# A change to a kernel

A Trainium2 kernel in raw Bass. Each change is traced through the code before it is run; then its result is given, and at the end why.

## The inputs

From the reference program:

~~~python
D_MODEL = 1024
BATCH = 1
SEQ = 256
DEPTH = 1
MEM_LEN = 256
EPS = 1e-6
D_FF = 2816
FFN_RES_WEIGHT = 0.5
CONV_A_WIDTH = D_MODEL
CONV_A_K = 3
SSM_D_INNER = 2 * D_MODEL
SSM_HEAD_DIM = 64
SSM_HEADS = SSM_D_INNER // SSM_HEAD_DIM
SSM_GROUPS = 4
SSM_STATE = 128
SSM_CONV_K = 4
SSM_CHUNK = 128
SSM_CONV_CH = SSM_D_INNER + 2 * SSM_GROUPS * SSM_STATE
XATTN_HEADS = 4
XATTN_HEAD_DIM = D_MODEL // XATTN_HEADS
XATTN_SCALE = 1.0 / math.sqrt(XATTN_HEAD_DIM)
IN_SIZES = (CONV_A_WIDTH, CONV_A_WIDTH, CONV_A_WIDTH,
            SSM_D_INNER, SSM_CONV_CH, SSM_HEADS,
            D_MODEL, D_MODEL)
D_IN_PROJ = sum(IN_SIZES)
IN_SPLITS = tuple(int(v) for v in np.cumsum(IN_SIZES)[:-1])
DEPTH_2 = 2
N_A_LAYERS = DEPTH_2 // 2
N_B_LAYERS = DEPTH_2 - N_A_LAYERS
GDN_HEADS = 6
GDN_DK = 128
GDN_DV = 128
GDN_QK_W = GDN_HEADS * GDN_DK
GDN_V_W = GDN_HEADS * GDN_DV
CONV_K = 4
CHUNK = 64
SWA_HEADS = 12
SWA_KV_HEADS = 2
SWA_DH = 64
SWA_GROUP = SWA_HEADS // SWA_KV_HEADS
def setup_inputs(seed=0):
    out = dict(first_inputs(seed))
    for name, value in second_inputs(seed + 1).items():
        if name != "x":
            out[name + "_2"] = value
    return out
def setup_inputs(seed=0):
    import zlib
    import numpy as np
    out = dict(_drawn_inputs(seed))
    spreads = {}
    factors = {'ffn1_norm': 3.738,
     'ssm_conv_b': 3.065,
     'ssm_d': 6.445,
     'ssm_norm': 4.315,
     'xattn_norm': 8.0,
     'mem_norm': 8.0,
     'ffn2_norm': 6.115,
     'ln_mix_2': 3.074,
     'ln_ffn_2': 2.882,
     'ln_mem_2': 8.0,
     'gdn_norm_2': 5.333,
     'swa_sinks_2': 43.401,
     'ln_kv_2': 8.0}
    for name, (base, spread) in spreads.items():
        noise = np.random.default_rng([zlib.crc32(name.encode()), seed]).standard_normal(out[name].shape)
        drawn = base * np.exp(spread * noise) if base else spread * noise
        out[name] = jnp.asarray(drawn.astype(out[name].dtype))
    for name, factor in factors.items():
        out[name] = (out[name] * factor).astype(out[name].dtype)
    return out
~~~

## The kernel

This version passes the check below. Parts that the changes do not touch are left out, as marked.

~~~python
from contextlib import ExitStack
import numpy as np
import concourse.bass as bass
from concourse import mybir
F32 = mybir.dt.float32
F32R = mybir.dt.float32r
I32 = mybir.dt.int32
ALU = mybir.AluOpType
ACT = mybir.ActivationFunctionType
AX = mybir.AxisListType
P = 128
S = 256
# ... lines 13 to 33 left out
ORDER = [
# ... lines 35 to 39 left out
    ("mem2k", 2, "row"), ("mem2v", 2, "pair"), ("ba", 1, "row"), ("qkv", 9, "row"),
# ... lines 41 to 45 left out
KIND = {name: kind for name, _, kind in ORDER}
# ... lines 47 to 71 left out
HEADS = {"xatt": ["x"] * 4, "matt0": ["m"] * 4, "att2": ["m"] * 4 + ["s"] * 12}
PER = {"xatt": 1, "matt0": 2, "att2": 2}
HEAD0 = {"xatt": 0, "matt0": 4, "att2": 8}
OUT0 = {"xatt": 0, "matt0": 4, "att2": 6}
ATT2 = [("R", 0), ("R", 1), ("T", 0), ("T", 1), ("T", 2), ("R", 2), ("O", 0), ("T", 3), ("T", 4), ("O", 1), ("T", 5), ("T", 6),
        ("R", 3), ("O", 2), ("T", 7), ("T", 8), ("O", 3), ("T", 9), ("T", 10), ("O", 4), ("T", 11), ("T", 12), ("O", 5),
        ("T", 13), ("T", 14), ("O", 6), ("T", 15), ("O", 7)]
# ... lines 79 to 85 stand in the diff
U0 = {}
_u = 0
# ... lines 88 to 93 stand in the diff
_p = 0
for _name, _n in [(g, 8) for g in GAINS] + [
        ("conv_a", 24), ("ssm_conv", 96), ("ssm_conv_b", 24), ("ssm_d", 16), ("ssm_norm", 16),
        ("dt_bias", 1), ("a_log", 1), ("gdn_conv", 72), ("gdn_norm", 1), ("gdn_dt_bias", 1),
        ("gdn_a_log", 1), ("sinks", 12), ("inv_freq", 1), ("eps", 1)]:
    PC[_name] = _p
# ... lines 100 to 108 left out
for _i, _name in enumerate(NORM):
    STAT[_name] = _i + 1
TURN = {n: i for i, n in enumerate([n for n in NORM if n != "final"])}
SPL = {n: i for i, n in enumerate(["ffn0", "mix", "xattn", "ffn1", "mix_a", "ffn2", "kv", "mix_b", "ffn3"])}
# ... lines 113 to 117 left out
XN = {n: i for i, n in enumerate(["mix", "xattn", "mix_a", "kv", "out"])}
def build(nc, x_in, mem_in, mem2_in, pos_in, w_in, par_in, ident_in, ones_in, tri_in, lvl_in, rope_in,
          band_in, out):
    ctx = ExitStack()
    with ctx:
        at = [(nc.sbuf_base + 31) // 32 * 32]
        names = [0]
        def place(name, shape, dt, kb):
            names[0] += 1
            return nc.alloc_sbuf_tensor_at(f"{name}_{names[0]}", shape, dt, offset=at[0] + int(kb * 1024))
# ... lines 128 to 133 left out
        HB = 88
        h_hi = place("h_hi", [P, FT, S], F32R, HB)
        h_lo = place("h_lo", [P, FT, S], F32R, HB + 22)
        WB = HB + 44
        CB = WB + 68
        ident = place("ident", [P, P], F32, CB)
        ones = place("ones", [P, P], F32, CB + 0.5)
        tri = place("tri", [P, 384], F32, CB + 1)
# ... lines 142 to 169 left out
        x_dt = place("x_dt", [P, 4, 2, 512], F32, HB)
        cbm = place("cbm", [P, 4, 384], F32, HB + 16)
        bc = [place("bc", [P, 4, S], F32, WB + 16 + 4 * i) for i in range(2)]
        dec = [place("dec", [P, 4, 384], F32, kb_) for kb_ in (HB + 38, WB + 56, WB + 62)]
# ... lines 174 to 183 left out
        qkv = place("qkv", [P, 18, S], F32, WB)
# ... lines 185 to 188 left out
        lt = place("lt", [P, 6, 384], F32, WB + 38)
        a_t = place("a_t", [P, 6, 384], F32, WB + 47)
        kb = place("kb", [P, 6, S], F32, HB + 12)
        l2sq = [place("l2sq", [P, 2, S], F32, WB + 20 + 2 * i) for i in range(4)]
        grow = [place("grow", [P, S], F32, HB + i) for i in range(7)]
        lrow = place("lrow", [P, S], F32, HB + 8)
        brow = place("brow", [P, S], F32, HB + 9)
        pick = place("pick", [P, 6, P], F32, HB + 18)
        ones_at = place("ones_at", [P, 76], F32, CB + 7.3125)
        ostat = place("ostat", [P, 3, 12], F32, CB + 7.625)
        iX = place("iX", [P, GS, P], F32, HB)
        iY = place("iY", [P, GS, P], F32, HB + 6)
        iQ = place("iQ", [P, GS, P], F32, HB + 12)
        iE = [place("iE", [P, GS, P], F32, HB + 18 + 6 * i) for i in range(2)]
        gdec = place("gdec", [P, 6, 384], F32, HB + 24)
        lvl = place("lvl", [P, 7, P], F32, HB + 33)
        vb = place("vb", [P, 2, 6, P], F32, HB + 37)
        vn = [place("vn", [P, 6, P], F32, HB + 18 + 3 * i) for i in range(2)]
        r1 = place("r1", [P, 6, P], F32, HB + 12)
        og = place("og", [P, 4, 3, P], F32, HB)
        osq = [place("osq", [P, 3, P], F32, HB + 15 + 1.5 * i) for i in range(2)]
        kz = place("kz", [P, 2, 2, S], F32, HB + 8)
        vz = place("vz", [P, 2, 2, 2, P], F32, HB + 12)
        mkz = place("mkz", [P, 4, S], F32, HB + 16)
        mvz = place("mvz", [P, 2, 4, P], F32, HB + 30)
# ... lines 214 to 223 left out
        bank = [ctx.enter_context(nc.psum_tensor(f"bank{i}", [P, 2, S], F32)) for i in range(8)]
# ... lines 225 to 235 left out
        unit_done, unit_free = sem("unit_done"), sem("unit_free")
        s0_done, acc_part, x_up, x_turned, x_in_done = sem("s0_done"), sem("acc_part"), sem("x_up"), sem("x_turned"), sem("x_in_done")
        n_sq, n_sd, n_rs, n_xn, n_t, n_hi, n_lo = [sem(f"norm_{s}") for s in ("sq", "sd", "rs", "xn", "t", "hi", "lo")]
        m_sq, m_sum, m_sd, m_rs, m_t, mem_hi, mem_lo = [sem(f"mem_{s}") for s in ("sq", "sum", "sd", "rs", "t", "hi", "lo")]
        for s in ("loaded_x0", "loaded_x1", "loaded_par", "loaded_const", "loaded_mem", "loaded_mem2", "loaded_lvl", "loaded_pos", "loaded_band",
                  "ffn_act", "ffn_t", "ffn_hi", "ffn_lo", "short_act", "short_cv", "conv_tap", "conv_first", "conv_act", "short_hi",
# ... lines 242 to 248 stand in the diff
        W = sems
        def bank_of(u):
            return bank[5 + u % 3]
        def done(stage, n=None):
            return P0[stage] + 2 * (NUM[stage] if n is None else n)
        def x_at(name, s):
            change = NORM[name][0]
            k = UPDATES.index(change)
            return 4 * k + (4 if s else 3 if KIND.get(change) == "proj" else 2)
        def stat_of(name, what):
            o = 6 * (STAT[name] % 2) + 2 * ("sum", "root", "rstd").index(what)
# ... lines 260 to 276 left out
        def att2_unit(what, i):
            return U0["att2"] + ATT2.index((what, i))
# ... lines 279 to 281 left out
        ROW_STEPS = ["alog", "abs", "exp", "one", "ln", "den", "rec", "ratio", "log1p", "tiny", "sum", "dt", "la", "ones", "scan"]
        GDN_STEPS = ["zero", "bias"] + ROW_STEPS + ["bexp", "bone", "brec"]
        def chain(eng, s, steps, name, make):
            i = steps.index(name)
# ... lines 286 to 288 left out
        def unit_of(stage, what, i):
            n = att_seq(len(HEADS[stage]), PER[stage]).index((what, i))
# ... lines 291 to 302 left out
        def flat(b):
            return b[:].rearrange("p a c -> p (a c)")
        def quads(b, n=4):
            return b[:].rearrange("p a (k c) -> p (a k) c", k=2)[:, 0:n, :]
# ... lines 307 to 310 left out
        def _(sp):
            for q, (c, h) in enumerate(PIECES):
# ... lines 313 to 321 left out
        @block.gpsimd
        def _(pool):
            def lows(a, n):
                for q in range(a, n):
                    pool.wait_ge(hi_made, q + 1)
# ... lines 327 to 332 stand in the diff
                for c in range(2):
                    nc.gpsimd.tensor_tensor(iE[i % 2][:, 6 * c:6 * c + 6, :], lt[:, :, 256 * c:256 * c + P],
                                            lvl[:, i:i + 1, :].to_broadcast([P, 6, P]), ALU.mult).then_inc(W["lev_p"], 1)
            level(1)
            for li, lev in enumerate(LEVELS[:-1]):
                if li < 4:
                    lows(P0["wo0"] + li, P0["wo0"] + li + 1)
                pool.wait_ge(unit_done, U0[f"inv{lev}"] + 3)
                level(li + 2)
            lows(P0["wo0"] + 4, NPIECE)
        @block.tensor
        def _(pe):
            mm = nc.tensor.matmul
            def row_stage(name, hi, lo, ready=None, tiles=2, sub=None, halves=(0, 1)):
                j0, n = sub or (0, NUM[name])
                for j in range(j0, j0 + n):
# ... lines 349 to 351 left out
                    elif G0[name] + j > 3:
                        pe.wait_ge(row_free, G0[name] + j - 3)
                    for h in halves:
                        q = P0[name] + 2 * j + h
                        pe.wait_ge(split_done, q + 1)
                        for t in range(tiles):
                            for k in range(4):
                                if ready and j == j0 and t == 0:
                                    ready(4 * h + k)
                                a = slice(k * S + t * P, k * S + t * P + P)
# ... lines 362 to 497 left out
            def start_unit(u):
                if u >= 3:
                    pe.wait_ge(unit_free, u - 2)
                return bank_of(u)
# ... lines 502 to 534 left out
            def attention(stage, q_of, k_of, v_of, probs, pt):
                heads, per, h0 = HEADS[stage], PER[stage], HEAD0[stage]
                def scores(i):
                    b = bank[i % 4]
                    if i >= 4:
                        pe.wait_ge(W["at_exp"], h0 + i - 3)
                    kind = heads[i]
# ... lines 542 to 554 left out
                for what, i in att_seq(len(heads), per):
                    b = start_unit(unit_of(stage, what, i))
                    if what == "T":
                        pe.wait_ge(W["at_p"], h0 + i + 1)
# ... lines 559 to 587 left out
            def x_turn(i):
                pe.wait_ge(W["conv_act"], 2 * i + 2)
# ... lines 590 to 635 left out
            pe.wait_ge(W["conv_act"], 12)
# ... lines 637 to 690 left out
            def gain_and_mem2():
                for n in range(2):
                    b = start_unit(U0["gfin"] + n)
                    pe.wait_ge(W["gain_diag"], 1)
                    for k in range(4):
                        m = mm(quads(b)[:, k, :], ones[:], gdiag[:, 4 * n + k, :], start=k == 0, stop=k == 3, skip_group_check=True)
                    m.then_inc(unit_done, 1)
                mem_sum(1, sq_main, bank[NB])
                pe.wait_ge(unit_free, U0["bacols"])
# ... lines 700 to 707 left out
            pe.wait_ge(W["picks"], 2)
            for j in range(9):
                row_stage("qkv", u_hi, u_lo, sub=(j, 1))
                if 2 <= j < 8:
                    n = j - 2
                    pe.wait_ge(W["gl_sq"], n + 1)
                    for t in range(2):
                        r = 2 * n + t + (26 if n >= 3 else 0)
                        m = mm(bank[NB][0:38, 0, :], ones_at[:, 37 - r:75 - r], l2sq[n % 4][:, t, :], start=r == 0, stop=r == 37)
                    m.then_inc(W["gl_sum"], 1)
# ... lines 718 to 724 stand in the diff
            pe.wait_ge(W["g_step"], len(GDN_STEPS))
            for c in range(2):
                m = nc.tensor.transpose(b[:, 0, 64 * c:64 * c + 38], grow[6][0:38, c * P:c * P + P], ident[0:38, 0:38])
            m.then_inc(unit_done, 1)
            pe.wait_ge(W["picks"], 3)
            spread("gc", 0, grow[6])
            spread("gc", 1, grow[6])
            row_stage("mq0", u_hi, u_lo, halves=(0,))
            pe.wait_ge(W["gl_rs"], 2)
            spread("gc", 2, grow[6])
            spread("kb", 0, brow)
            row_stage("mq0", u_hi, u_lo, halves=(1,))
            spread("kb", 1, brow)
            spread("kb", 2, brow)
            spread("kn", 0, lrow)
            def gate(j, h):
                g = G0["gz"] + j
# ... lines 742 to 778 stand in the diff
            pe.wait_ge(row_free, G0["gz"] + 2)
            for li, lev in enumerate(LEVELS):
                last = li == len(LEVELS) - 1
                for n in range(3):
                    b = start_unit(U0[f"inv{lev}"] + n)
                    pe.wait_ge(unit_free, U0[f"inv{lev}"] + n - 2)
                    pe.wait_ge(W["lev_p"], 2 * li + 2)
# ... lines 786 to 795 stand in the diff
                        if not last:
                            mm(b[:, s // 2, o], iY[:, 4 * n + s, :], iQ[:, 4 * n + s, :], start=True, stop=True)
# ... lines 798 to 803 stand in the diff
                    bb = b[:].rearrange("p a (k c) -> p (a k) c", k=2)
                    for h in range(3):
                        m = fn(bb[:, h, :], 3 * n + h)
                    m.then_inc(unit_done, 1)
            memory = attention("matt0", lambda i: [mq[64 * (i % 2):64 * (i % 2) + 64, i // 2, :]],
# ... lines 809 to 811 left out
            six("v0", lambda o, h: mm(o, iY[:, h, :], vb[:, 0, h, :], start=True, stop=True))
            gate(2, 0)
            next(memory)
            pe.wait_ge(unit_free, U0["v0"] + 2)
            six("lv", lambda o, h: mm(o, lt[:, h, P:S], vn[0][:, h, :], start=True, stop=True))
            gate(2, 1)
            next(memory)
            pe.wait_ge(unit_free, U0["lv"] + 2)
            six("v1", lambda o, h: mm(o, iY[:, 6 + h, :], r1[:, h, :], start=True, stop=True))
# ... lines 821 to 823 left out
            for n in range(4):
                b = start_unit(U0["o"] + n)
                c, g = n // 2, n % 2
                for t in range(3):
                    h = 3 * g + t
                    m = mm(quads(b)[:, t, :], a_t[:, h, c * P:c * P + P], vn[0][:, h, :], start=True, stop=c == 0)
                    if c:
                        m = mm(quads(b)[:, t, :], a_t[:, h, S:384], vn[1][:, h, :], start=False, stop=True)
# ... lines 832 to 837 left out
            for n in range(4):
# ... lines 839 to 842 left out
                for t in range(3):
                    m = nc.tensor.transpose(quads(b)[:, t, :], og[:, n, t, :], ident[:])
# ... lines 845 to 893 left out
            def heads_out(o):
                b = start_unit(att2_unit("O", o))
                pe.wait_ge(unit_free, att2_unit("T", 2 * o + 1) + 1)
                for t in range(2):
                    h = 2 * o + t
                    for mc in range(2):
                        p0 = P if h >= 4 and mc else 0
# ... lines 901 to 960 left out
        def _(act):
# ... lines 962 to 1020 left out
            def ffn(f, early, before_down=None):
                name, norm = f"ffn{f}_up", f"ffn{f}"
                def gate(j, s):
                    r = 2 * j + s
                    if s:
                        act.wait_ge(piece_done, done(name, 2 * j + 2))
                    else:
                        act.wait_ge(s0_done, S0[name] + j + 1)
                    if j >= 2:
                        act.wait_ge(row_free, G0[name] + 2 * (j - 2) + s + 1)
                    fn(act_g[j % 2][:, s, :], bank[FB[r % 3]][:, 0, :], ACT.Silu,
                       scale=stat_of(norm, "rstd")[:, s:s + 1]).then_inc(W["ffn_act"], 1)
# ... lines 1033 to 1050 left out
            def attention(stage, scale, probs):
                heads, per, h0 = HEADS[stage], PER[stage], HEAD0[stage]
# ... lines 1053 to 1061 left out
                for i, kind in enumerate(heads):
                    act.wait_ge(W["at_max"], h0 + i + 1)
# ... lines 1064 to 1099 left out
            for p in range(2):
                a = P0["gate_a"] + 4 * p
                after(a + 1)
                for s in range(2):
# ... lines 1104 to 1107 left out
                    fn(y_a[:, s, 512 * p:512 * p + 512], flat(bank[(G0["gate_a"] + 2 * p + s) % 4]), ACT.Sigmoid).then_inc(row_free, 1)
# ... lines 1109 to 1124 left out
            def conv(stage, wname, bname, dst, k, n, then=lambda j: None):
# ... lines 1126 to 1136 left out
                def second(j):
                    act.wait_ge(row_free, G0[stage] + j + 1)
                    fn(dst[:, 2 * j:2 * j + 2, :], dst[:, 2 * j:2 * j + 2, :], ACT.Silu).then_inc(W["conv_act"], 1)
# ... lines 1140 to 1158 left out
            def evict(name, p, dst, what):
                for s in range(2):
# ... lines 1161 to 1164 left out
                    fn(dst[:, s, 512 * p:512 * p + 512], flat(bank[(G0[name] + 2 * p + s) % 4]), what).then_inc(row_free, 1)
            def bc_load(hg):
# ... lines 1167 to 1169 left out
                act.dma_start(bc[hg % 2][:].rearrange("p h s -> p (h s)"), src.to_broadcast([P, 4 * S])).then_inc(W[f"bc_landed{hg % 2}"], 16)
# ... lines 1171 to 1175 left out
            def y_square(g):
                for c in range(2):
                    i = 2 * g + c
                    act.wait_ge(W["y_gated"], i + 1)
                    fn(flat(y_bank(g, c)), z[:, c, 512 * g:512 * g + 512], ACT.Square, accum_out=ostat[:, 0, i:i + 1]).then_inc(W["g_sq"], 1)
# ... lines 1181 to 1238 left out
            def merged_hi(s):
                for d in range(2):
                    i = 2 * s + d
                    act.wait_ge(W["mg_t"], i + 1)
                    fn(four(u_hi, d, s), quads(bank[4 + i]), ACT.Copy).then_inc(W["m_hi"], 1)
# ... lines 1244 to 1270 left out
            def mem2_norm():
                mem_squares(1, sq_main)
                for n in range(2):
                    act.wait_ge(unit_done, U0["gfin"] + n + 1)
                    fn(gfin[:, 512 * n:512 * n + 512], flat(bank_of(U0["gfin"] + n)), ACT.Copy, scale=float(P)).then_inc(unit_free, 1)
# ... lines 1276 to 1296 left out
            def l2(j):
# ... lines 1298 to 1305 left out
                if 0 <= n < 6:
                    if n >= 4:
                        act.wait_ge(W["gl_sum"], n - 3)
                    act.wait_ge(W["conv_act"], 12 + n + 1)
                    fn(l2sq[n % 4][:], qkv[:, 2 * n:2 * n + 2, :], ACT.Square).then_inc(W["gl_sq"], 1)
                if j == 7:
                    act.wait_ge(W["gl_sum"], 6)
                    fn(lrow[0:38, :], bank[NB][0:38, 0, :], ACT.Sqrt, bias=col("eps", 0, 0, 38)).then_inc(W["gl_root"], 1)
# ... lines 1314 to 1318 left out
            def gate(j):
                act.wait_ge(piece_done, done("gz", j + 1))
                fn(gz[:, :, S * j:S * j + S], bank[(G0["gz"] + j) % 4 if j < 2 else NB][:], ACT.Silu).then_inc(row_free, 1)
            for n in range(3):
                act.wait_ge(W["gseg"], n + 1)
                fn(gdec[:, 2 * n:2 * n + 2, :], gdec[:, 2 * n:2 * n + 2, :], ACT.Exp).then_inc(W["gexp"], 1)
# ... lines 1325 to 1328 left out
            for li, lev in enumerate(LEVELS):
                for n in range(3):
                    u = U0[f"inv{lev}"] + n
                    act.wait_ge(unit_done, u + 1)
                    if li:
                        act.wait_ge(W["s_step"], 3 * (li - 1) + n + 1)
                    fn(iQ[:, 4 * n:4 * n + 4, :], bank_of(u)[:].rearrange("p a (k c) -> p (a k) c", k=2), ACT.Copy).then_inc(W["lev_q"], 1)
# ... lines 1336 to 1338 left out
            def o_square(n):
# ... lines 1340 to 1342 left out
                fn(osq[n % 2][:], quads(bank_of(U0["o"] + n), 3), ACT.Square).then_inc(W["go_sq"], 1)
# ... lines 1344 to 1355 left out
            for n in range(4):
                u, c, g = U0["on"] + n, n // 2, n % 2
                act.wait_ge(unit_done, u + 1)
                fn(u_hi[:, 3 * g:3 * g + 3, c * P:c * P + P], quads(bank_of(u), 3), ACT.Identity, scale=col("gdn_norm")).then_inc(W["go_hi"], 1)
# ... lines 1360 to 1397 left out
            def out_hi(o):
                u = att2_unit("O", o)
                act.wait_ge(unit_done, u + 1)
                fn(h_hi[:, out_tile("att2", o), :], bank_of(u)[:, 0, :], ACT.Copy).then_inc(W["at_hi"], 1)
# ... lines 1402 to 1440 left out
        def _(dve):
# ... lines 1442 to 1448 left out
            def lo_part(name, s, gain, hi=u_hi, lo=u_lo, turn=None):
                turn = turn or name
                a = slice(s * P, s * P + P)
                for kt in range(KT):
                    if kt % 4 == 0:
                        dve.wait_ge(n_hi, 16 * SPL[name] + 8 * s + kt + 4)
                    v.scalar_tensor_tensor(out=lo[:, kt, a], in0=turned(turn, s, kt), scalar=col(gain, kt), in1=hi[:, kt, a].bitcast(F32),
                                           op0=ALU.mult, op1=ALU.subtract).then_inc(n_lo, 1)
# ... lines 1457 to 1471 left out
            def hid_lo(f, j):
                dve.wait_ge(W["ffn_hi"], 11 * f + j + 1)
                a = slice(2 * j, 2 * j + 2)
                v.tensor_tensor(h_lo[:, a, :], bank[TB][:], h_hi[:, a, :].bitcast(F32), ALU.subtract).then_inc(W["ffn_lo"], 1)
# ... lines 1476 to 1535 left out
                do("la", lambda: v.tensor_scalar(q[1], q[dt], r[5][0:n, 0:1], -1.0, ALU.mult, ALU.mult))
# ... lines 1537 to 1541 left out
            def mem_norm(k, gain, sq, r, hi, lo):
# ... lines 1543 to 1551 left out
                for q in range(4):
                    dve.wait_ge(mem_hi, 4 * k + q + 1)
                    a = slice(2 * q, 2 * q + 2)
                    v.tensor_tensor(lo[:, a, :], sq[:, a, :], hi[:, a, :].bitcast(F32), ALU.subtract).then_inc(mem_lo, 1)
# ... lines 1556 to 1560 left out
            def attention(stage, scale, probs, pt):
                heads, per, h0 = HEADS[stage], PER[stage], HEAD0[stage]
                seq = att_seq(len(heads), per)
                def row_max(i):
                    dve.wait_ge(W["at_score"], h0 + i + 1)
                    v.tensor_reduce(stat(0, i), bank[i % 4][:], AX.X, ALU.max).then_inc(W["at_row"], 1)
                    dve.wait_ge(W["at_row"], h0 + i + 1)
# ... lines 1568 to 1571 left out
                def normalise(i):
                    p = probs[i % 4]
                    dve.wait_ge(W["at_exp"], h0 + i + 1)
# ... lines 1575 to 1580 left out
                def evacuate(n):
# ... lines 1582 to 1587 left out
                    else:
# ... lines 1589 to 1594 left out
                        v.tensor_tensor(lo, o, hi.bitcast(F32), ALU.subtract).then_inc(unit_free, 1)
# ... lines 1596 to 1612 left out
            for kt in range(KT):
                dve.wait_ge(n_hi, 2 * kt + 2)
                v.scalar_tensor_tensor(out=u_lo[:, kt, :], in0=xf[:, kt, :], scalar=col("ffn1_norm", kt), in1=u_hi[:, kt, :].bitcast(F32),
                                       op0=ALU.mult, op1=ALU.subtract).then_inc(n_lo, 2)
            dve.wait_ge(W["loaded_const"], 48)
            for s in range(2):
                for d in range(2):
                    dve.wait_ge(x_turned, 2 * s + d + 1)
                    v.tensor_copy(x[:, s, 512 * d:512 * d + 512], flat(bank[4 + 2 * s + d])).then_inc(x_in_done, 1)
# ... lines 1622 to 1648 left out
            for j in range(4):
# ... lines 1650 to 1653 left out
                v.tensor_tensor(h_lo[:, a, :], cc[:, a, :], h_hi[:, a, :].bitcast(F32), ALU.subtract).then_inc(W["short_lo"], 1)
            for p in range(2):
                for s in range(2):
# ... lines 1657 to 1661 left out
                    v.tensor_tensor(y_a[:, s, a], y_a[:, s, a], flat(bank[(G0["short_out"] + 2 * p + s) % 4]), ALU.mult).then_inc(row_free, 1)
# ... lines 1663 to 1667 left out
            def beside(j):
# ... lines 1669 to 1671 left out
                if j == 6:
                    u = U0["cols"]
                    dve.wait_ge(unit_done, u + 1)
                    v.tensor_copy(cols[:].rearrange("p a h -> p (a h)"), bank_of(u)[:, 0, 0:P]).then_inc(unit_free, 1)
                    dve.wait_ge(unit_free, u + 1)
                if 7 <= j < 11:
                    i = j - 7
                    for c in range(2):
                        u = U0["xn"] + 2 * i + c
                        dve.wait_ge(unit_done, u + 1)
                        v.tensor_tensor(x_dt[:, i, c, :].rearrange("p (h c) -> p h c", c=64),
                                        flat(bank_of(u)).rearrange("p (h c) -> p h c", c=64),
                                        cols[:, c, 8 * i:8 * i + 8].unsqueeze(2).to_broadcast([P, 8, 64]), ALU.mult).then_inc(unit_free, 1)
            cnt = taps("xbc", "ssm_conv", xbc, 4, 12, 0, beside)
            for g in range(4):
                u = U0["cb"] + g
                dve.wait_ge(unit_done, u + 1)
                v.tensor_tensor(cbm[:, g, :], flat(bank_of(u))[:, 0:384], tri[:], ALU.mult).then_inc(unit_free, 1)
# ... lines 1690 to 1698 left out
            def y_gate(g):
                dve.wait_ge(W["y_mm"], 2 * g + 2)
                a = slice(512 * g, 512 * g + 512)
                for c in range(2):
                    v.tensor_tensor(z[:, c, a], z[:, c, a], flat(y_bank(g, c)), ALU.mult).then_inc(W["y_gated"], 1)
# ... lines 1704 to 1720 left out
            for hg in range(NHG):
# ... lines 1722 to 1727 left out
                v.tensor_tensor(dec[hg % 3][:], dec[hg % 3][:], cbm[:, hg // 2:hg // 2 + 1, :].to_broadcast([P, 4, 384]), ALU.mult).then_inc(W["decay"], 1)
# ... lines 1729 to 1749 left out
            def merged_lo(i):
                s, d = i // 2, i % 2
                dve.wait_ge(W["m_hi"], i + 1)
                v.tensor_tensor(four(u_lo, d, s), quads(bank[4 + i]), four(u_hi, d, s).bitcast(F32), ALU.subtract).then_inc(W["m_lo"], 1)
# ... lines 1754 to 1768 left out
            def values(p):
                for s in range(2):
                    if s:
                        dve.wait_ge(piece_done, P0["mem_v"] + 4 * p + 4)
                    else:
                        dve.wait_ge(s0_done, S0["mem_v"] + p + 1)
                    v.tensor_copy(v_n[:, s, 512 * p:512 * p + 512], flat(bank[(G0["mem_v"] + 2 * p + s) % 4])).then_inc(row_free, 1)
# ... lines 1776 to 1798 left out
            dve.wait_ge(unit_free, U0["bacols"])
            dve.wait_ge(x_up, 4 * UPDATES.index("final"))
# ... lines 1801 to 1821 left out
            chain(dve, W["g_step"], GDN_STEPS, "bias",
# ... lines 1823 to 1825 left out
            v.memset(ones_at[:], 0.0).then_inc(W["picks"], 1)
            dve.wait_ge(W["picks"], 1)
            v.memset(ones_at[:, 37:38], 1.0).then_inc(W["picks"], 1)
            for p0 in (0, 32):
                m = v.tensor_copy(pick[p0:p0 + 6, :, :], ident[p0:p0 + 6, p0:p0 + 6].unsqueeze(2).to_broadcast([6, 6, P]))
            m.then_inc(W["picks"], 1)
            gates = row_chain(W["g_step"], GDN_STEPS, grow, 6, 3, 6)
            SHARE = [1, 1, 3, 3, 4]
            def beside(j):
# ... lines 1835 to 1837 left out
                if j == 5:
                    chain(dve, W["g_step"], GDN_STEPS, "bone", lambda: v.tensor_scalar(grow[5][32:38, :], grow[6][32:38, :], 1.0, None, ALU.add))
                    chain(dve, W["g_step"], GDN_STEPS, "brec", lambda: v.reciprocal(grow[6][32:38, :], grow[5][32:38, :]))
                if j == 7:
                    dve.wait_ge(W["gl_root"], 1)
                    v.reciprocal(lrow[0:38, :], lrow[0:38, :]).then_inc(W["gl_rs"], 1)
                    dve.wait_ge(W["gl_rs"], 1)
                    v.tensor_tensor(brow[32:38, :], lrow[32:38, :], grow[6][32:38, :], ALU.mult).then_inc(W["gl_rs"], 1)
            taps("qkv", "gdn_conv", qkv, 4, 9, cnt, beside)
            u = U0["bacols"]
            dve.wait_ge(unit_done, u + 1)
            cf = cols[:].rearrange("p a h -> p (a h)")
            v.tensor_copy(cf[:, 0:P].rearrange("p (k c) -> p k c", c=64)[:, :, 0:38],
                          bank_of(u)[:, 0, 0:P].rearrange("p (k c) -> p k c", c=64)[:, :, 0:38]).then_inc(unit_free, 1)
            dve.wait_ge(unit_free, U0["bacols"] + 1)
            for n in range(3):
                u = U0["gc"] + n
                b = bank_of(u)
                dve.wait_ge(unit_done, u + 1)
                for t in range(2):
                    hh = 2 * n + t
                    v.tensor_scalar(gdec[:, hh, 0:S], b[:, t, :], cf[:, hh:hh + 1], 0.0, ALU.subtract, ALU.min)
                    m = v.tensor_scalar(gdec[:, hh, S:384], b[:, t, P:S], cf[:, 64 + hh:65 + hh], 0.0, ALU.subtract, ALU.min)
                m.then_inc(W["gseg"], 1)
                dve.wait_ge(W["gseg"], n + 1)
                dve.sem_inc(unit_free, 1)
# ... lines 1864 to 1905 stand in the diff
                v.tensor_copy(iX[:, 4 * n:4 * n + 4, :], quads(bank_of(u))).then_inc(unit_free, 1)
# ... lines 1907 to 1912 stand in the diff
                    if not last:
                        v.tensor_tensor(iX[:, a, :], iX[:, a, :], quads(bank_of(u0 + n)), ALU.subtract).then_inc(unit_free, 1)
                        v.tensor_tensor(iY[:, a, :], iY[:, a, :], quads(bank[n]), ALU.subtract).then_inc(W["lev_x"], 1)
                    else:
                        v.tensor_tensor(iY[:, a, :], iY[:, a, :], quads(bank[n]), ALU.subtract).then_inc(unit_free, 1)
# ... lines 1918 to 1920 left out
            for n in range(2):
                u = U0["v0"] + n
                dve.wait_ge(unit_done, u + 1)
                v.tensor_copy(vn[0][:, 3 * n:3 * n + 3, :], quads(bank_of(u), 3)).then_inc(unit_free, 1)
            next(memory)
            for n in range(2):
                u = U0["lv"] + n
                dve.wait_ge(unit_done, u + 1)
                v.tensor_tensor(r1[:, 3 * n:3 * n + 3, :], vb[:, 1, 3 * n:3 * n + 3, :], quads(bank_of(u), 3), ALU.subtract).then_inc(unit_free, 1)
            next(memory)
            for n in range(2):
                u = U0["v1"] + n
                dve.wait_ge(unit_done, u + 1)
                v.tensor_copy(vn[1][:, 3 * n:3 * n + 3, :], quads(bank_of(u), 3)).then_inc(unit_free, 1)
            next(memory)
            next(memory)
            def o_sum(n):
                dve.wait_ge(W["go_sq"], n + 1)
                v.tensor_reduce(ostat[:, 0, 3 * n:3 * n + 3], osq[n % 2][:], AX.X, ALU.add).then_inc(W["go_sum"], 1)
            def o_gated(n):
# ... lines 1941 to 1947 left out
                for t in range(3):
                    h = 3 * g + t
                    m = v.scalar_tensor_tensor(out=og[:, n, t, :], in0=quads(bank_of(u))[:, t, :], scalar=r[:, t:t + 1],
# ... lines 1951 to 1961 left out
            for n in range(4):
# ... lines 1963 to 1965 left out
                v.scalar_tensor_tensor(out=u_lo[:, 3 * g:3 * g + 3, a], in0=quads(bank_of(u), 3), scalar=col("gdn_norm"),
                                       in1=u_hi[:, 3 * g:3 * g + 3, a].bitcast(F32), op0=ALU.mult, op1=ALU.subtract).then_inc(unit_free, 1)
# ... lines 1968 to 2017 left out
            def rope(n):
# ... lines 2019 to 2022 left out
                v.tensor_tensor(rtmp[0][:], b[:], cs[:, 0:1, :].to_broadcast([P, 2, S]), ALU.mult).then_inc(W["rope_cs"], 1)
                v.tensor_tensor(rtmp[1][:], b[:], cs[:, 1:2, :].to_broadcast([P, 2, S]), ALU.mult).then_inc(W["rope_cs"], 1)
# ... lines 2025 to 2045 left out
            def turned_out(n):
                u = att2_unit("R", n)
                dve.wait_ge(unit_done, u + 1)
                if n == 0:
                    v.tensor_copy(kz[0:64, 0, :, :], bank_of(u)[0:64])
                    v.tensor_copy(kz[64:P, 1, :, :], bank_of(u)[64:P]).then_inc(unit_free, 1)
                else:
                    v.tensor_copy(q2[:, 2 * n - 2:2 * n, :], bank_of(u)[:]).then_inc(unit_free, 1)
            def probs_out(i):
# ... lines 2055 to 2057 left out
                v.tensor_copy(flat(pt_s[i % 4])[:, 0:n], flat(bank_of(u))[:, 0:n]).then_inc(unit_free, 1)
            def out_lo(o):
                u, t = att2_unit("O", o), out_tile("att2", o)
                dve.wait_ge(W["at_hi"], OUT0["att2"] + o + 1)
                v.tensor_tensor(h_lo[:, t, :], bank_of(u)[:, 0, :], h_hi[:, t, :].bitcast(F32), ALU.subtract).then_inc(unit_free, 1)
# ... lines 2063 to 2065 left out
            v.tensor_copy(ident_r[:], ident[:]).then_inc(W["band_up"], 1)
# ... lines 2067 to 2110 left out
def _constants():
    i = np.arange(P)
    tri = np.zeros((P, 384), np.float32)
    keep = (i[None, :] >= i[:, None]).astype(np.float32)
    tri[:, 0:P], tri[:, P:2 * P], tri[:, 2 * P:] = keep, 1.0, keep
    lvl = np.zeros((P, 7, P), np.float32)
# ... lines 2117 to 2132 left out
    return np.eye(P, dtype=np.float32), np.full((P, P), 1.0 / P, np.float32), tri, lvl, rot, inv, band
# ... lines 2134 to 2147 left out
def kernel(**inputs):
# ... lines 2149 to 2151 left out
    ident, ones, tri, lvl, rot, inv, band = _constants()
# ... lines 2153 to 2206 left out
~~~

## The check

Each version is built for the chip and then run in the instruction-level simulator with its race detector on. The run must end, and the outputs must be finite and agree with the reference within bounds. A version can fail by a data race, a semaphore race, a deadlock, NaN or inf, wrong values, a read of memory that it has not written, or a refusal by the build. The simulator fills memory that was never written with NaN and refuses most reads of bytes that still belong to an earlier tile.

## Change 1, to the kernel above

~~~diff
--- before.py
+++ after.py
@@ -79,7 +79,7 @@
 GS = 12
 LEVELS = [2, 4, 8, 16, 32, 64]
 SMALL = [("cols", 1), ("xn", 8), ("cb", 4), ("xatt", 8), ("gfin", 2),
-         ("bacols", 1), ("gc", 3), ("kb", 3), ("kn", 3), ("qn", 3), ("vb", 4), ("la", 12), ("x0", 3)]
+         ("bacols", 1), ("gc", 3), ("kb", 3), ("kn", 3), ("la", 6), ("x0", 3)]
 SMALL += [(f"inv{b}", 3) for b in LEVELS]
 SMALL += [("v0", 2), ("matt0_a", 1), ("lv", 2), ("matt0_b", 1), ("v1", 2), ("matt0_c", 2), ("o", 4), ("matt0_d", 2), ("on", 4),
           ("att2", 28)]
@@ -88,6 +88,10 @@
 for _name, _n in SMALL:
     U0[_name] = _u
     _u += _n
+EXTRA = [("qn", 0), ("qn", 1), ("qn", 2), ("vb", 0), ("vb", 1), ("vb", 2), ("vb", 3), ("at", 0), ("at", 1), ("at", 2), ("at", 3),
+         ("at", 4), ("at", 5)]
+EXTRA_AT = {lev: EXTRA[3 + 2 * i:5 + 2 * i] for i, lev in enumerate(LEVELS)}
+EXTRA_BANK = [3, 4, 2] + [4 - i % 2 for i in range(10)]
 GAINS = ["ffn1_norm", "mix_norm", "mem_norm", "xattn_norm", "ffn2_norm", "ln_mem_2", "final_norm",
          "ln_mix_a", "ln_ffn_a", "ln_kv_2", "ln_mix_b", "ln_ffn_b", "ln_final_2"]
 PC = {}
@@ -242,7 +246,7 @@
                   "short_lo", "row_step", "scratch", "bc_landed0", "bc_landed1", "seg", "seg_exp", "decay", "x_d", "y_mm", "y_gated",
                   "g_sq", "g_sd", "g_rs", "g_n", "y_t", "y_hi", "y_lo", "mg_part", "merged", "mg_t", "m_hi", "m_lo", "at_score",
                   "at_max", "at_row", "at_exp", "at_den", "at_p", "at_hi", "sink_up", "band_up", "at_rec", "rope_cs", "zeroed", "mem_heads", "s_step", "gl_sq", "gl_sum",
-                  "gl_root", "gl_rs", "picks", "g_step", "gseg", "gexp", "gdecay", "lev_e", "lev_p", "lev_q", "lev_x", "go_sq",
+                  "gl_root", "gl_rs", "picks", "g_step", "gseg", "ex_done", "ex_free", "gexp", "gdecay", "lev_e", "lev_p", "lev_q", "lev_x", "go_sq",
                   "go_sum", "go_root", "go_rs", "go_hi", "rope_tab", "rope_sin", "rope_t", "gain_diag", "out_made",
                   "out_done"):
             sem(s)
@@ -327,6 +331,10 @@
                     nc.gpsimd.tensor_tensor(w_lo[:, q % RAW, :], raw[:, q % RAW, :],
                                             w_hi[:, q % HI, :].bitcast(F32), ALU.subtract).then_inc(split_done, 1)
             lows(0, P0["wo0"])
+            for n in range(3):
+                pool.wait_ge(W["gexp"], n + 1)
+                nc.gpsimd.tensor_tensor(gdec[:, 2 * n:2 * n + 2, :], gdec[:, 2 * n:2 * n + 2, :],
+                                        tri[:].unsqueeze(1).to_broadcast([P, 2, 384]), ALU.mult).then_inc(W["gdecay"], 1)
             pool.wait_ge(W["loaded_lvl"], 16)
             pool.wait_ge(unit_free, U0["x0"])
             def level(i):
@@ -718,7 +726,7 @@
             def spread(stage, n, rows_):
                 b = start_unit(U0[stage] + n)
                 for t in range(2):
-                    p0 = 0 if stage in ("gc", "qn") else 32
+                    p0 = 0 if stage == "gc" else 32
                     m = mm(b[:, t, :], pick[p0:p0 + 6, 2 * n + t, :], rows_[p0:p0 + 6, :], start=True, stop=True)
                 m.then_inc(unit_done, 1)
             b = start_unit(U0["bacols"])
@@ -742,37 +750,42 @@
                 if h == 0:
                     pe.wait_ge(row_free, g - 3)
                 nat_piece("gz", j, h, bank[g % 4 if j < 2 else NB], u_hi, u_lo)
+            def extra(kind, n):
+                e = EXTRA.index((kind, n))
+                b = bank[EXTRA_BANK[e]]
+                if e >= 3:
+                    pe.wait_ge(W["ex_free"], e - 1)
+                if kind == "qn":
+                    for t in range(2):
+                        m = mm(b[:, t, :], pick[0:6, 2 * n + t, :], lrow[0:6, :], start=True, stop=True)
+                elif kind == "vb":
+                    c, h0 = n // 2, 3 * (n % 2)
+                    for h in range(3):
+                        m = nc.tensor.transpose(quads(b)[:, h, :], qkv[:, 12 + h0 + h, c * P:c * P + P], ident[:])
+                else:
+                    pe.wait_ge(W["ex_free"], 3)
+                    mm(b[:, 0, :], qkv[:, 6 + n, 0:P], qkv[:, n, :], start=True, stop=True)
+                    m = mm(b[:, 1, 0:P], qkv[:, 6 + n, P:S], qkv[:, n, P:S], start=True, stop=True)
+                m.then_inc(W["ex_done"], 1)
             gate(0, 0)
             spread("kn", 1, lrow)
             spread("kn", 2, lrow)
-            spread("qn", 0, lrow)
+            for h in range(6):
+                if h == 2:
+                    for n in range(3):
+                        extra("qn", n)
+                b = start_unit(U0["la"] + h)
+                if h == 0:
+                    pe.wait_ge(unit_free, U0["la"])
+                mm(b[:, 0, :], qkv[:, 6 + h, 0:P], kb[:, h, :], start=True, stop=True)
+                mm(b[:, 1, 0:P], qkv[:, 6 + h, P:S], kb[:, h, P:S], start=True, stop=True).then_inc(unit_done, 1)
             gate(0, 1)
-            spread("qn", 1, lrow)
-            spread("qn", 2, lrow)
-            def values(n):
-                c, h0 = n // 2, 3 * (n % 2)
-                b = start_unit(U0["vb"] + n)
-                for h in range(3):
-                    m = nc.tensor.transpose(quads(b)[:, h, :], qkv[:, 12 + h0 + h, c * P:c * P + P], ident[:])
-                m.then_inc(unit_done, 1)
-            pe.wait_ge(W["conv_act"], 21)
-            values(0)
             gate(1, 0)
-            values(1)
-            values(2)
-            values(3)
-            gate(1, 1)
-            for n in range(12):
-                h = n // 2
-                b = start_unit(U0["la"] + n)
-                if n == 0:
-                    pe.wait_ge(unit_free, U0["vb"])
-                r = kb[:, h] if n % 2 == 0 else qkv[:, h]
-                mm(b[:, 0, :], qkv[:, 6 + h, 0:P], r, start=True, stop=True)
-                mm(b[:, 1, 0:P], qkv[:, 6 + h, P:S], r[:, P:S], start=True, stop=True).then_inc(unit_done, 1)
             for n in range(3):
+                if n == 1:
+                    gate(1, 1)
                 b = start_unit(U0["x0"] + n)
-                pe.wait_ge(W["lev_x"], 1)
+                pe.wait_ge(W["lev_x"], 2 if n else 1)
                 for s in range(4):
                     m = nc.tensor.transpose(b[:, s // 2, s % 2 * P:s % 2 * P + P], iY[:, 4 * n + s, :], ident[:])
                 m.then_inc(unit_done, 1)
@@ -786,10 +799,16 @@
                     for s in range(4):
                         m = mm(b[:, s // 2, s % 2 * P:s % 2 * P + P], iE[(li + 1) % 2][:, 4 * n + s, :], iX[:, 4 * n + s, :], start=True, stop=True)
                     m.then_inc(unit_done, 1)
+                for kind, n in EXTRA_AT[lev]:
+                    if kind == "vb":
+                        pe.wait_ge(W["conv_act"], 21)
+                    extra(kind, n)
+                if li == 0:
+                    pe.wait_ge(W["ex_free"], 3)
                 for n in range(3):
                     pe.wait_ge(W["lev_q"], 3 * li + n + 1)
                     if li:
-                        pe.wait_ge(W["lev_x"], 1 + 3 * (li - 1) + n + 1)
+                        pe.wait_ge(W["lev_x"], 2 + 3 * (li - 1) + n + 1)
                     b, b2 = bank_of(U0[f"inv{lev}"] + n), bank[n]
                     for s in range(4):
                         o = slice(s % 2 * P, s % 2 * P + P)
@@ -798,6 +817,7 @@
                         m = mm(b2[:, s // 2, o], iQ[:, 4 * n + s, :], iY[:, 4 * n + s, :], start=True, stop=True)
                     m.then_inc(W["s_step"], 1)
             pe.wait_ge(unit_free, U0["v0"])
+            pe.wait_ge(W["ex_free"], len(EXTRA))
             def six(stage, fn):
                 for n in range(2):
                     b = start_unit(U0[stage] + n)
@@ -1864,42 +1884,45 @@
             def scaled(stage, n):
                 u = U0[stage] + n
                 dve.wait_ge(unit_done, u + 1)
-                a = slice(2 * n, 2 * n + 2) if stage == "qn" else slice(6 + 2 * n, 8 + 2 * n)
+                a = slice(6 + 2 * n, 8 + 2 * n)
                 if stage == "kb":
                     v.tensor_tensor(kb[:, 2 * n:2 * n + 2, :], qkv[:, a, :], bank_of(u)[:], ALU.mult).then_inc(unit_free, 1)
                 else:
-                    v.scalar_tensor_tensor(out=qkv[:, a, :], in0=bank_of(u)[:], scalar=float(P) ** -0.5 if stage == "qn" else 1.0,
-                                           in1=qkv[:, a, :], op0=ALU.mult, op1=ALU.mult).then_inc(unit_free, 1)
+                    v.tensor_tensor(qkv[:, a, :], bank_of(u)[:], qkv[:, a, :], ALU.mult).then_inc(unit_free, 1)
             scaled("kb", 0)
             scaled("kb", 1)
             scaled("kb", 2)
             copy_rows("mq0", lambda j: mq[:])
             for n in range(3):
                 scaled("kn", n)
-            for n in range(3):
-                scaled("qn", n)
-            for n in range(4):
-                u, c, h0 = U0["vb"] + n, n // 2, 3 * (n % 2)
+            dve.wait_ge(W["gdecay"], 3)
+            for h in range(6):
+                u = U0["la"] + h
                 dve.wait_ge(unit_done, u + 1)
-                v.tensor_tensor(vb[:, c, h0:h0 + 3, :], quads(bank_of(u), 3),
-                                cf[:, 64 * c + 32 + h0:64 * c + 35 + h0].unsqueeze(2).to_broadcast([P, 3, P]), ALU.mult).then_inc(unit_free, 1)
-            for n in range(3):
-                dve.wait_ge(W["gexp"], n + 1)
-                v.tensor_tensor(gdec[:, 2 * n:2 * n + 2, :], gdec[:, 2 * n:2 * n + 2, :],
-                                tri[:].unsqueeze(1).to_broadcast([P, 2, 384]), ALU.mult).then_inc(W["gdecay"], 1)
-            dve.wait_ge(W["gdecay"], 3)
-            for n in range(12):
-                u, h = U0["la"] + n, n // 2
-                dve.wait_ge(unit_done, u + 1)
-                v.tensor_tensor((lt if n % 2 == 0 else a_t)[:, h, :], flat(bank_of(u))[:, 0:384], gdec[:, h, :], ALU.mult).then_inc(unit_free, 1)
+                v.tensor_tensor(lt[:, h, :], flat(bank_of(u))[:, 0:384], gdec[:, h, :], ALU.mult).then_inc(unit_free, 1)
+            def extra(kind, n):
+                e = EXTRA.index((kind, n))
+                b = bank[EXTRA_BANK[e]]
+                dve.wait_ge(W["ex_done"], e + 1)
+                if kind == "qn":
+                    a = slice(2 * n, 2 * n + 2)
+                    i = v.scalar_tensor_tensor(out=qkv[:, a, :], in0=b[:], scalar=float(P) ** -0.5, in1=qkv[:, a, :], op0=ALU.mult, op1=ALU.mult)
+                elif kind == "vb":
+                    c, h0 = n // 2, 3 * (n % 2)
+                    i = v.tensor_tensor(vb[:, c, h0:h0 + 3, :], quads(b, 3),
+                                        cf[:, 64 * c + 32 + h0:64 * c + 35 + h0].unsqueeze(2).to_broadcast([P, 3, P]), ALU.mult)
+                else:
+                    i = v.tensor_tensor(a_t[:, n, :], flat(b)[:, 0:384], gdec[:, n, :], ALU.mult)
+                i.then_inc(W["ex_free"], 1)
             dve.wait_ge(unit_free, U0["x0"])
             dve.wait_ge(W["loaded_lvl"], 16)
+            dve.wait_ge(W["ex_done"], 3)
             for c in range(2):
-                v.tensor_tensor(iE[0][:, 6 * c:6 * c + 6, :], lt[:, :, 256 * c:256 * c + P],
-                                lvl[:, 0:1, :].to_broadcast([P, 6, P]), ALU.mult).then_inc(W["lev_e"], 1)
-            dve.wait_ge(W["lev_e"], 2)
-            v.tensor_tensor(iY[:], ident[:].unsqueeze(1).to_broadcast([P, GS, P]), iE[0][:], ALU.subtract).then_inc(W["lev_x"], 1)
-            dve.wait_ge(W["lev_x"], 1)
+                a = slice(6 * c, 6 * c + 6)
+                v.tensor_tensor(iE[0][:, a, :], lt[:, :, 256 * c:256 * c + P], lvl[:, 0:1, :].to_broadcast([P, 6, P]), ALU.mult).then_inc(W["lev_e"], 1)
+                dve.wait_ge(W["lev_e"], c + 1)
+                v.tensor_tensor(iY[:, a, :], ident[:].unsqueeze(1).to_broadcast([P, 6, P]), iE[0][:, a, :], ALU.subtract).then_inc(W["lev_x"], 1)
+            dve.wait_ge(W["lev_x"], 2)
             for n in range(3):
                 u = U0["x0"] + n
                 dve.wait_ge(unit_done, u + 1)
@@ -1907,6 +1930,11 @@
             for li, lev in enumerate(LEVELS):
                 last = li == len(LEVELS) - 1
                 u0 = U0[f"inv{lev}"]
+                if li == 0:
+                    for n in range(3):
+                        extra("qn", n)
+                for kind, n in EXTRA_AT[lev]:
+                    extra(kind, n)
                 for n in range(3):
                     a = slice(4 * n, 4 * n + 4)
                     dve.wait_ge(W["s_step"], 3 * li + n + 1)
~~~

### Trace

1. The hunks in order.
- SMALL: removes `qn` and `vb`, and shrinks `la` from 12 to 6 units of the rotating banks 5 to 7.
- EXTRA, EXTRA_AT, EXTRA_BANK: thirteen extras on banks 3, 4, 2, then 4, 3, 4, 3 and so on.
- Semaphores: adds `ex_done` and `ex_free`.
- Pool: the gdec times tri product moves from Vector to GpSimd.
- spread: drops its `qn` case.
- PE: adds `extra`, six `la` units on `kb` only, moves the gates, and `x0` waits `lev_x` 1 then 2.
- Levels: extras sit after each level's first matmuls; `lev_x` thresholds rise by one; `ex_free` is awaited at 3 and at 13.
- DVE: `scaled` loses `qn`, `a_t` is made in extras, and iE[0] and iY are made in two halves. Extras open each level.

2. EXTRA_AT. The slices `EXTRA[3 + 2*i:5 + 2*i]` give level 2: vb0, vb1; level 4: vb2, vb3; level 8: at0, at1; level 16: at2, at3; level 32: at4, at5; level 64: EXTRA[13:15], empty. With the three qn this is all 13, and PE and DVE walk the same order. The final `ex_free` wait for 13 can be met.

3. Extra banks. e=3 uses bank 4 and waits `ex_free` 2, which covers e=1 on bank 4. e=4 uses bank 3 and waits 3, covering e=0. e=5 on bank 4 waits 4, covering e=3. e=12 on bank 3 waits 11, covering e=10. The level products use banks 0 to 2 and the rotating banks 5 to 7. Of the extras only e=2 is on one of these, bank 2, and PE waits `ex_free` 3 at level 2 before the first products on banks 0 to 2, so extras and level products do not collide.

4. Could qn on banks 2, 3 and 4 meet a row stage? PE waited `unit_free` for U0["la"], so all kn units are freed, and DVE copied mq0 before them. Whether gz's banks are 2 or 3 depends on G0, which is left out, as is NB. No claim is made on this.

5. New GpSimd operands: gdec and tri are both SBUF F32, so no PSUM is involved. GpSimd waits `gexp` n+1, and DVE waits `gdecay` 3 before `lt`. Those reads are ordered.

6. Could the moved product hang? GpSimd reaches it only after `lows(0, P0["wo0"])`. DVE needs `gdecay` 3 to free `la`, so PE stops at `la` unit 3 with only gate(0,0) consumed. If gz directly precedes wo0, five pieces (gate 0,1; 1,0; 1,1; 2,0; 2,1) must be made ahead of PE. The old order already held two gz pieces and four wo0 pieces unconsumed, because gate(2,0) follows the levels and `lows` up to wo0+4 precedes level(5). That is six, so five fit the rings on this reading. RAW, HI and the middle of ORDER are left out, so some risk stays.

7. Overlap of qn operands with iE[0] and iY. `pick` is at HB+18 to 21 and iE[0] at HB+18 to 24. `lrow` is at HB+8 to 9 and iY at HB+6 to 12. The qn matmuls read both. DVE's `dve.wait_ge(W["ex_done"], 3)` precedes both writes and closes this. `kb` at HB+12 to 18 lies under iQ; its last reads end before the `unit_free` wait for U0["x0"].

8. Halved iY. The `lev_x` count is 2 after the halves. x0 unit 0 reads iY 0 to 3, inside half 0, with wait 1. Units 1 and 2 wait 2. Later thresholds of 2 + 3*(li-1) + n + 1 match. This closes. PE has gate(1,1) between x0 units 0 and 1, which needs nothing from DVE's x0 copies beyond rows.

9. Operands of the late extras. vb is at HB+37 to 43, and lvl is at HB+33 to 36.5, so they are apart. a_t is in WB. The `at` extra reads `gdec[:, n, :]`. How long does gdec live? gdec is [P, 6, 384] F32, 9 KiB, at HB+24 to HB+33. iE[1] is [P, 12, 128] F32, 6144 bytes, at HB + 18 + 6 = HB+24 to HB+30. They share 6 KiB: heads 0 to 3 of gdec, at 1.5 KiB each. Before the change, all twelve `la` products had read gdec before `unit_free` reached U0["x0"], which GpSimd awaits before level(1). That wait now covers only the `lt` products.

10. First trip. GpSimd `level(1)` writes iE[1] after `unit_free` U0["x0"], so gdec heads 0 to 3 become level products. PE waits `lev_p` 2 for inv2, and DVE's at0 comes two levels later. The overwrite is ordered before at0's read, so at0 certainly multiplies by the wrong numbers. They are finite.

11. Is any such pair unordered? `level(3)` writes iE[1] after unit_done of inv4, and PE waits `lev_p` 6 before inv8, ahead of issuing at0, so it is ordered. Now `level(5)`: at li=3 GpSimd does `pool.wait_ge(unit_done, U0["inv16"] + 3)` and writes iE[1], its c=1 half being HB+27 to HB+30. PE increments that unit_done and then issues at2 and at3. DVE waits `ex_done` 10 and reads gdec[2] at HB+27 to 28.5, then gdec[3] at HB+28.5 to 30.

12. Does anything order these? GpSimd's wait involves neither `ex_done` nor `ex_free`, and the later `lev_p` wait of PE (10, for inv32) comes after at2 and at3 are issued. DVE's wait is on PE, which had required only `lev_p` 8. So the read of gdec[2] and gdec[3] and the write of iE[1] have no order either way. at0 and at1 against `level(5)` are ordered, since inv16 starts on units DVE frees after them. at4 and at5 read HB+30 to 33, outside iE[1].

13. Weighing. Two faults share one cause, a gdec that outlives its bytes. The corrupted a_t for heads 0 to 3 would show in the outputs only at the final comparison. The unordered GpSimd write against DVE reads is there on every schedule and is met during the run at level 16. The forecast is a data race, with wrong values behind it.

Verdict before the run: it fails with a data race (chance of passing: 3 in 100).

### Result

The version read memory that it had not written, or went out of bounds.

~~~text
RuntimeError: Attempt to read data for sbuf tensor gdec_121_169 (id: 126) accessed memory that's potentially conflicting with
  - iE_120_168 (line 131, 
~~~

## Trying a fix

Steps 9 and 10 found this. In the cut message the read is gdec_121; iE_120, numbered just before it, is iE[1], written by `level(1)`. The products for `a_t` need the decay preserved before `unit_free` reaches U0["x0"]; `a_t` has its shape and can hold it.

~~~diff
--- before.py
+++ after.py
@@ -1900,4 +1900,5 @@
                 u = U0["la"] + h
                 dve.wait_ge(unit_done, u + 1)
+                v.tensor_copy(a_t[:, h, :], gdec[:, h, :])
                 v.tensor_tensor(lt[:, h, :], flat(bank_of(u))[:, 0:384], gdec[:, h, :], ALU.mult).then_inc(unit_free, 1)
             def extra(kind, n):
@@ -1913,5 +1914,5 @@
                                         cf[:, 64 * c + 32 + h0:64 * c + 35 + h0].unsqueeze(2).to_broadcast([P, 3, P]), ALU.mult)
                 else:
-                    i = v.tensor_tensor(a_t[:, n, :], flat(b)[:, 0:384], gdec[:, n, :], ALU.mult)
+                    i = v.tensor_tensor(a_t[:, n, :], flat(b)[:, 0:384], a_t[:, n, :], ALU.mult)
                 i.then_inc(W["ex_free"], 1)
             dve.wait_ge(unit_free, U0["x0"])
~~~

Each copy precedes the `lt` product whose `unit_free` increment GpSimd and DVE await, so gdec is dead before `level(1)` and the copied decay is complete before at0. The late multiply is in place, and no count or space total changes. The new risk is an earlier owner of WB+47 to WB+56 still live when the copies start; left-out placements hide that. Bank conflicts with left-out row groups could also remain. A pass is likelier. Chance of passing: 82 in 100.

The patched version passed the check.

The run confirms that the version with both hunks passes; it tested neither alone, and the patched version was not run on a chip. The patch cures the fault: `a_t` carries the decay past the reuse of `gdec`. It adds six Vector instructions, one copy for each head. Letting GpSimd write its `tri` product straight into `a_t`, read by both products, is another place to mend (not run).

## Why change 1 failed

The deciding rule is the check's own: it refuses most reads of bytes that now hold another tensor's data, this one included. Before the change, `unit_free` at `U0["x0"]` covered all twelve products of `lt` and `a_t`, so every read of the decay came before `level(1)`.

A chip would be harmed (not run): the semaphores order the overwrite before the read, so `a_t` for heads 0 to 3 would be built from level products.

The trace in hindsight. Step 13 went wrong. Step 10 treated the ordered overwrite only as finite wrong numbers, and step 13 ranked the level 16 race above it.

It was assumed, unchecked, that such an overwrite stays silent until the outputs are compared. EXTRA_AT puts at0 at level 8, while the race of steps 11 and 12 needs `level(5)` beside at2 and at3 at level 16. The certain fault comes one level earlier, so the refused read was the first failure.

The recount of the race holds: the c = 1 half of `level(5)` writes HB+27 to HB+30, the bytes of `gdec[2]` and `gdec[3]`, and no printed wait orders it with their reads. No run shows it. The patched version does not have it, since its late extras read `a_t` and no longer `gdec`.

To carry over. When a change delays reads of a hand-placed buffer, compare its byte range with every buffer whose write is not ordered after the new last read, and recheck what the old guarding wait still covers. If the overwrite is ordered first, this checker in most cases stops at the read itself, before any comparison of outputs.
